# A change to a kernel

A Trainium2 kernel in raw Bass. Each change is traced through the code before it is run; then its result is given, and at the end why.

## The inputs

From the reference program:

~~~python
D_MODEL = 1024
BATCH = 1
SEQ = 256
DEPTH = 1
D_MIX = D_MODEL
GLA_HEADS = 4
GLA_HEAD_V = (D_MIX // 2) // GLA_HEADS
GLA_HEAD_K = GLA_HEAD_V // 2
GLA_GATE_RANK = 16
GLA_GATE_TAU = 16.0
GLA_CHUNK = 64
MOBA_HEADS = 4
MOBA_HEAD_DIM = (D_MIX - GLA_HEADS * GLA_HEAD_V) // MOBA_HEADS
MOBA_BLOCK = 256
MOBA_TOPK = 3
MOBA_QUERY_GROUP = 8
ROPE_THETA = 10000.0
D_FF = -(-8 * D_MODEL // (3 * 256)) * 256
EPS = 1e-6
GLA_QK = GLA_HEADS * GLA_HEAD_K
GLA_V = GLA_HEADS * GLA_HEAD_V
MOBA_W = MOBA_HEADS * MOBA_HEAD_DIM
IN_SIZES = (GLA_QK, GLA_QK, GLA_V, GLA_V, GLA_GATE_RANK, MOBA_W, MOBA_W, MOBA_W)
IN_OFFSETS = tuple(int(o) for o in np.cumsum((0,) + IN_SIZES))
D_IN_PROJ = IN_OFFSETS[-1]
kernel_name = "hymba_gla_moba_hybrid_block"
_drawn_inputs = setup_inputs
def setup_inputs(seed: int = 0) -> dict:
    key = jax.random.key(seed)
    ks = jax.random.split(key, 16)
    f32 = jnp.float32
    nrm = lambda k, shape, fan: jax.random.normal(k, shape, f32) * (fan ** -0.5)
    gain = lambda k, shape: 1.0 + 0.02 * jax.random.normal(k, shape, f32)
    x = jax.random.normal(ks[0], (BATCH, SEQ, D_MODEL), f32)
    offsets = jax.random.randint(ks[1], (BATCH, 1), 0, 1024, dtype=jnp.int32)
    positions = (offsets + jnp.arange(SEQ, dtype=jnp.int32)[None, :]).astype(jnp.int32)
    return {
        "x": x,
        "positions": positions,
        "norm1_gain": gain(ks[2], (DEPTH, D_MODEL)),
        "w_in": nrm(ks[3], (DEPTH, D_MODEL, D_IN_PROJ), D_MODEL),
        "w_gate_up": nrm(ks[4], (DEPTH, GLA_GATE_RANK, GLA_QK), GLA_GATE_RANK),
        "b_gate": 0.1 * jax.random.normal(ks[5], (DEPTH, GLA_QK), f32),
        "gla_out_gain": gain(ks[6], (DEPTH, GLA_HEAD_V)),
        "moba_out_gain": gain(ks[7], (DEPTH, MOBA_HEAD_DIM)),
        "w_out": nrm(ks[8], (DEPTH, D_MIX, D_MODEL), D_MIX),
        "norm2_gain": gain(ks[9], (DEPTH, D_MODEL)),
        "w_ffn_gate": nrm(ks[10], (DEPTH, D_MODEL, D_FF), D_MODEL),
        "w_ffn_up": nrm(ks[11], (DEPTH, D_MODEL, D_FF), D_MODEL),
        "w_ffn_down": nrm(ks[12], (DEPTH, D_FF, D_MODEL), D_FF),
        "final_norm_gain": gain(ks[13], (D_MODEL,)),
    }
def setup_inputs(seed=0):
    import zlib
    import numpy as np
    out = dict(_drawn_inputs(seed))
    spreads = {}
    factors = {'b_gate': 3.565,
     'gla_out_gain': 7.518,
     'moba_out_gain': 4.533,
     'norm2_gain': 4.757,
     'final_norm_gain': 2.75}
    for name, (base, spread) in spreads.items():
        noise = np.random.default_rng([zlib.crc32(name.encode()), seed]).standard_normal(out[name].shape)
        drawn = base * np.exp(spread * noise) if base else spread * noise
        out[name] = __import__('jax').numpy.asarray(drawn.astype(out[name].dtype))
    for name, factor in factors.items():
        out[name] = (out[name] * factor).astype(out[name].dtype)
    return out
~~~

## The kernel

This version passes the check below. Parts that the changes do not touch are left out, as marked.

~~~python
from contextlib import ExitStack
import numpy as np
import concourse.bass as bass
from concourse import mybir
P = 128
SEQ, D = 256, 1024
T = SEQ // P
KC = D // P
HEADS = 4
DV = 128
DK = 64
PAIRS = HEADS // 2
MID = P // 2
RANK = 16
TAU = 16.0
QK = HEADS * DK
W = HEADS * DV
HALF = DV // 2
D_FF = 2816
EPS = 1e-6
ROPE_THETA = 10000.0
GQK, GV, GR, LOW, MQ, MK, MV = np.cumsum([0, 2 * QK, W, W, RANK, W, W]).tolist()
BLOCKS = (GQK, MQ, MK, MV, GV, GR)
FF = 256
PHASES = D_FF // FF
UNIT = 2048
RAW, RING = 3, 6
IN_UNITS, OUT_UNITS = 2 * len(BLOCKS), 4
EARLY = 2
PHASE0 = IN_UNITS + OUT_UNITS
UNITS = PHASE0 + 3 * PHASES
LOOPED = (PHASES - 3) // 2
LOW_COPIES = [P, KC, P // (2 * RANK), RANK]
SCALE = float(DV) ** -0.5
GATE_UP_BANKS = ((0, 3), (2, 3))
X2T_BANKS = (0, 3, 1, 2)
X3_PARTS = ((0, 0, 512), (0, 512, 1024), (1, 0, 512), (1, 512, 768), (1, 768, 1024))
LAST_BANKS = (2, 0)
ROOT_D = float(D) ** -0.5
OUT1_DVE = ((0, 384), (384, 704))
OUT1_ACT = (704, 1024)
MASKED = -3.0e38
PI_BELOW = float(np.nextafter(np.float32(np.pi), np.float32(0)))
MAGIC = 1.5 * 2.0 ** 23
NORM1_ROW, NORM2_ROW, GLA_ROW, MOBA_ROW, GAIN_ROWS = 0, KC, 2 * KC, 2 * KC + 1, 2 * KC + 2
TWO_PI_BITS, TWO_PI_SCALE = 0x6487ED5110B4611A62633145C, 96
def two_pi_parts(n):
    rest, parts = TWO_PI_BITS, []
    for _ in range(n):
        grain = 1 << max(rest.bit_length() - 12, 0)
        part = rest // grain * grain
        parts.append(float(part) / 2.0 ** TWO_PI_SCALE)
        rest -= part
    return parts
def phase_unit(j):
    return PHASE0 + 3 * j - (1 if j else 0)
def fill(u):
    return u // RAW + (1 if u % RAW >= EARLY else 0)
def build_block(nc, x, positions, norm1_gain, w_in, w_gate_up, b_gate, gla_out_gain, moba_out_gain,
                w_out, norm2_gain, w_ffn_gate, w_ffn_up, w_ffn_down, final_norm_gain, inv_freq, out):
    f32, f32r, i32 = mybir.dt.float32, mybir.dt.float32r, mybir.dt.int32
    ALU = mybir.AluOpType
    ACT = mybir.ActivationFunctionType
    AX = mybir.AxisListType
    with ExitStack() as ctx:
        def sb(name, shape, dt=f32):
            return ctx.enter_context(nc.sbuf_tensor(name, [P, *shape], dt))
        def sem(name):
            return ctx.enter_context(nc.semaphore(name))
        acc = ctx.enter_context(nc.psum_tensor("acc", [P, 4, 512], f32))
        aux = ctx.enter_context(nc.psum_tensor("aux", [P, 4, 512], f32))
        raw = sb("raw", [RAW, UNIT])
        w_hi = sb("w_hi", [RING, UNIT], f32r)
        w_lo = sb("w_lo", [RING, UNIT], f32r)
        x_sb = sb("x_sb", [T, D])
        aT_hi = sb("aT_hi", [KC, SEQ], f32r)
        aT_lo = sb("aT_lo", [KC, SEQ], f32r)
        pT_hi = sb("pT_hi", [2, SEQ], f32r)
        pT_lo = sb("pT_lo", [2, SEQ], f32r)
        ident = sb("ident", [P])
        tri_mid = sb("tri_mid", [P], f32r)
# ... lines 82 to 114 left out
        reuse_b = sb("reuse_b", [1024])
        reuse_c = sb("reuse_c", [1536])
        reuse_d = sb("reuse_d", [1024])
        reuse_e = sb("reuse_e", [2048])
        reuse_f = sb("reuse_f", [2048])
        gate_bias = mv[:, 0, W - QK:W]
        rot_tmp = mv[:, :, 0:HEADS * HALF].rearrange("p t (h d) -> p t h d", h=HEADS)
        low_w = w_hi[:, RING - 1, 0:KC * P].rearrange("p (k r w n) -> p k r w n", k=KC, w=2, n=RANK)
        turns_hi = w_lo[:, RING - 2, 0:P]
        pos_i = reuse_c[0:T, 0:P].bitcast(i32)
        pos_rows = reuse_c[0:T, P:2 * P]
        freq_row = reuse_c[0:1, 2 * P:2 * P + HALF]
        freq_col = reuse_c[0:HALF, 3 * P:3 * P + 1]
        freq = acc[:, 3, P:P + HALF]
        warm = w_lo[:, RING - 1, 0:SEQ]
        gain_rows = reuse_d[:, 0:P]
        other_rows = reuse_d[:, P:2 * P]
        gain_f = reuse_a[:, :]
        gqk = reuse_a[:, :].rearrange("p (t n) -> p t n", t=T)
        o_gla = reuse_a[:, :].rearrange("p (t h v) -> p t h v", t=T, h=HEADS)
        soft = reuse_b[:, 0:512].rearrange("p (t n) -> p t n", t=T)
        log_a = reuse_b[:, 512:1024].rearrange("p (t n) -> p t n", t=T)
        log_hi = pT_hi[:, :, :].rearrange("p k s -> p (k s)")
        log_lo = pT_lo[:, :, :].rearrange("p k s -> p (k s)")
        a_gla = reuse_b[:, :].rearrange("p (t h s) -> p t h s", t=T, h=HEADS)
        q_mid, k_mid = (reuse_c[:, 512 * i:512 * i + 512].rearrange("p (t n) -> p t n", t=T) for i in range(2))
        k_end, q_cum = (reuse_c[:, 1024 + QK * i:1024 + QK * (i + 1)] for i in range(2))
        squares = reuse_c[:, 0:1024]
        silu_g = reuse_c[:, 0:512].rearrange("p (t n) -> p t n", t=T)
        hidden = reuse_c[:, 512:1024].rearrange("p (t n) -> p t n", t=T)
        out_sb = reuse_e[:, :].rearrange("p (t n) -> p t n", t=T)
        m_raw = reuse_d[:, :].rearrange("p (t h d) -> p t h d", t=T, h=HEADS)
        o_moba = m_raw
        m_flat = reuse_d[:, :].rearrange("p (t n) -> p t n", t=T)
        m_rot = reuse_e[:, :].rearrange("p (w t h d) -> p w t h d", w=2, t=T, h=HEADS)
        s_0 = reuse_e[:, 0:512].rearrange("p (h k) -> p h k", h=HEADS)
        s_1 = reuse_e[:, 512:1536].rearrange("p (h k) -> p h k", h=HEADS)
        mT = reuse_f[:, :].rearrange("p (w h s) -> p w h s", w=2, h=HEADS)
        probT = reuse_f[:, 0:1536].rearrange("p (b h q) -> p b h q", b=3, h=HEADS)
        silu_r = reuse_f[:, 0:1024].rearrange("p (t h v) -> p t h v", t=T, h=HEADS)
        ang, turns, turns_lo, sin_arg = (reuse_e[:, n * T * HALF:(n + 1) * T * HALF] for n in range(4))
        x_loaded = [sem(f"x_loaded_{part}") for part in ("tile0_left", "tile0_right", "tile1_left", "tile1_right")]
        rows_loaded = sem("rows_loaded")
        norm1_loaded = sem("norm1_loaded")
        low_loaded = sem("low_loaded")
        bias_loaded = sem("bias_loaded")
        first_loaded = [sem(f"first_loaded_{n}") for n in range(4 * EARLY)]
        warm_built = sem("warm_built")
# ... lines 163 to 194 left out
        rstd_ready = sem("rstd_ready")
# ... lines 196 to 225 left out
        moba_in_psum = sem("moba_in_psum")
        update_in_psum = sem("update_in_psum")
        states_ready = sem("states_ready")
        gla_in_psum = sem("gla_in_psum")
        sq_ready = sem("sq_ready")
        silu_r_ready = sem("silu_r_ready")
        heads_ready = sem("heads_ready")
        headsT_in_psum = sem("headsT_in_psum")
        headsT_hi_ready = sem("headsT_hi_ready")
        headsT_lo_ready = sem("headsT_lo_ready")
        mixed_in_psum = sem("mixed_in_psum")
        x2_ready = sem("x2_ready")
        x2T_in_psum = sem("x2T_in_psum")
        x2T_hi_ready = sem("x2T_hi_ready")
        x2T_lo_ready = sem("x2T_lo_ready")
        gu_in_psum = sem("gu_in_psum")
        silu_ready = sem("silu_ready")
        hidden_ready = sem("hidden_ready")
        hiddenT_in_psum = sem("hiddenT_in_psum")
        hiddenT_hi_ready = sem("hiddenT_hi_ready")
        hiddenT_lo_ready = sem("hiddenT_lo_ready")
        down_in_psum = sem("down_in_psum")
        x3_ready = sem("x3_ready")
        x3_sums_ready = sem("x3_sums_ready")
        gained = sem("gained")
        partial_in_psum = sem("partial_in_psum")
        partial_added = sem("partial_added")
        ms_first_ready = sem("ms_first_ready")
        ms_ready = sem("ms_ready")
        out0_left_ready = sem("out0_left_ready")
        out0_right_ready = sem("out0_right_ready")
        out1_by_dve = sem("out1_by_dve")
        out1_right_ready = sem("out1_right_ready")
        block = ctx.enter_context(nc.Block())
        @block.sync
        def _(sp):
            def load_first(n):
                sp.dma_start(raw[:, n // 4, (n % 4) * 512:(n % 4 + 1) * 512],
                             w_in[0, n * P:(n + 1) * P, BLOCKS[0]:BLOCKS[0] + 512]).then_inc(first_loaded[n], 16)
            for n in range(2 * T):
                t, cols = n // 2, slice(n % 2 * 512, n % 2 * 512 + 512)
                sp.dma_start(x_sb[:, t, cols], x[0, t * P:(t + 1) * P, cols]).then_inc(x_loaded[n], 16)
            for n in range(KC):
                load_first(n)
            def load_unit(slot, parts):
                for dst, src in parts:
                    sp.dma_start(dst, src).then_inc(raw_loaded[slot], 16)
            def rows_unit(slot, w, row, n_rows, col, width):
                buf = raw[:, slot, :].rearrange("p (k n) -> p k n", k=n_rows)
                half = n_rows // 2
                load_unit(slot, [(buf[:, h * half:(h + 1) * half, :],
                                  w[row + h * half * P:row + (h + 1) * half * P, col:col + width]
                                  .rearrange("(k p) n -> p k n", p=P)) for h in range(2)])
            def gate_up_unit(slot, j, h):
                buf = raw[:, slot, :].rearrange("p (k w n) -> p k w n", k=4, w=2)
                rows = slice(4 * P * h, 4 * P * (h + 1))
                load_unit(slot, [(buf[:, :, g, :], w[0, rows, bass.ds(j * FF, FF)].rearrange("(k p) n -> p k n", p=P))
                                 for g, w in enumerate((w_ffn_gate, w_ffn_up))])
            def down_unit(slot, j):
                buf = raw[:, slot, :].rearrange("p (k n) -> p k n", k=2)
                load_unit(slot, [(buf[:, k, :], w_ffn_down[0, bass.ds(j * FF + k * P, P), :]) for k in range(2)])
            def raw_free(u):
                if isinstance(u, int) and u < RAW + EARLY:
                    sp.wait_ge(first_lo_ready, 4 * (u - RAW + 1))
                else:
                    sp.wait_ge(lo_ready, u - RAW - EARLY + 1)
# ... lines 292 to 294 left out
            for row, n_rows, src in ((NORM2_ROW, KC, norm2_gain.rearrange("l (k p) -> (l k) p", p=P)),
                                     (GLA_ROW, 1, gla_out_gain), (MOBA_ROW, 1, moba_out_gain)):
                sp.dma_start(other_rows[row - KC:row - KC + n_rows, :], src).then_inc(rows_loaded, 16)
            sp.wait_ge(up_zeroed, 1)
            for n in range(2):
# ... lines 300 to 308 left out
            def ffn_units(j, u, slot, with_down=True):
                for h in range(2):
                    raw_free(u + h)
                    gate_up_unit((slot + h) % RAW, j, h)
                if with_down:
                    raw_free(u + 2)
                    down_unit((slot + 2) % RAW, j - 1)
# ... lines 316 to 325 left out
            for ready, n, t, (lo, hi) in ((out0_left_ready, 1, 0, (0, 512)), (out0_right_ready, 1, 0, (512, D)),
                                          (out1_by_dve, 1, 1, OUT1_DVE[0]), (out1_by_dve, 2, 1, OUT1_DVE[1])):
                sp.wait_ge(ready, n)
                sp.dma_start(out[0, t * P:(t + 1) * P, lo:hi], out_sb[:, t, lo:hi]).then_inc(out_stored, 16)
            sp.wait_ge(out_stored, 16 * 5)
        @block.gpsimd
        def _(pool):
            n_seq = [0]
            def then(ins):
                n_seq[0] += 1
                ins.then_inc(pool_seq, 1)
                pool.wait_ge(pool_seq, n_seq[0])
# ... lines 338 to 366 left out
            def wide_rstd(norm, t):
                pool.wait_ge(ss_ready, norm * T + t + 1)
                then(nc.gpsimd.tensor_scalar(ms[:, norm, t:t + 1], ss[:, norm, t:t + 1], 1.0 / D, EPS, ALU.mult, ALU.add))
                nc.gpsimd.tensor_tensor(rstd[:, norm, t:t + 1], ms[:, norm, t:t + 1], minus_half[:, 0:1],
                                        ALU.pow).then_inc(rstd_ready, 1)
# ... lines 372 to 397 left out
        def _(pe):
            def product(dst, k, t, right_hi, right_lo, first, last, left_hi=aT_hi, left_lo=aT_lo):
                tok = slice(t * P, (t + 1) * P)
                nc.tensor.matmul(dst, left_hi[:, k, tok], right_hi, start=first, stop=False)
                nc.tensor.matmul(dst, left_hi[:, k, tok], right_lo, start=False, stop=False)
                return nc.tensor.matmul(dst, left_lo[:, k, tok], right_hi, start=False, stop=last)
            def unit_ready(u):
                pe.wait_ge(hi_ready, u - EARLY + 1)
                pe.wait_ge(lo_ready, u - EARLY + 1)
            def weights(slot, width, k, lo=0, hi=None):
                hi = width if hi is None else hi
                return (w_hi[:, slot, k * width + lo:k * width + hi], w_lo[:, slot, k * width + lo:k * width + hi])
            def warm_up(n):
                for _ in range(n):
                    nc.tensor.matmul(acc[:, 2, 0:SEQ], warm[:, 0:P], warm, start=True, stop=True)
# ... lines 413 to 419 left out
            def x_transposed(t, banks):
                for bank in banks:
                    for k in (2 * bank, 2 * bank + 1):
                        last = nc.tensor.transpose(aux[:, bank, (k % 2) * SEQ + t * P:(k % 2) * SEQ + (t + 1) * P],
                                                   x_sb[:, t, k * P:(k + 1) * P], ident[:, :])
                    if t == T - 1:
                        last.then_inc(xT_in_psum, 1)
# ... lines 427 to 459 left out
            def other_gains():
                pe.wait_ge(gains_ready, 1)
                pe.wait_ge(rows_loaded, 48)
                nc.tensor.transpose(aux[:, 3, 0:GAIN_ROWS - KC], other_rows[0:GAIN_ROWS - KC, :],
                                    ident[0:GAIN_ROWS - KC, 0:GAIN_ROWS - KC]).then_inc(gains_in_psum, 1)
            def gate_low():
                pe.wait_ge(low_hi_ready, 1)
                pe.wait_ge(low_lo_ready, 1)
                pe.wait_ge(xT_hi_ready, KC)
                pe.wait_ge(xT_lo_ready, KC)
                for k in range(KC):
                    left = w_hi[:, RING - 1, k * P:(k + 1) * P]
                    nc.tensor.matmul(aux[:, 2, 0:SEQ], left, aT_hi[:, k, :], start=k == 0, stop=False)
                    last = nc.tensor.matmul(aux[:, 2, 0:SEQ], left, aT_lo[:, k, :], start=False, stop=k == KC - 1)
                last.then_inc(low_in_psum, 1)
# ... lines 475 to 489 left out
            def transposes(bank, blocks):
                for n, src in enumerate(blocks):
                    last = nc.tensor.transpose(aux[:, bank, n * P:(n + 1) * P], src, ident[:, :])
                return last
            def logits():
                pe.wait_ge(lowT_ready, 1)
                pe.wait_ge(up_loaded, 32)
                for t in range(T):
                    last = nc.tensor.matmul(aux[:, 1, t * QK:(t + 1) * QK], lowT[:, t * P:(t + 1) * P], w_up[:, :], start=True, stop=True)
                last.then_inc(logits_in_psum, 1)
            def cumulate():
                pe.wait_ge(log_a_ready, 1)
                pe.wait_ge(consts_built, 1)
                nc.tensor.matmul(aux[:, 2, :], tri_mid[:, :], log_hi, start=True, stop=False)
                nc.tensor.matmul(aux[:, 2, :], tri_mid[:, :], log_lo, start=False, stop=True)
                for t, tri in enumerate((tri_rest, tri_cum)):
                    cols = slice(t * QK, (t + 1) * QK)
                    nc.tensor.matmul(aux[:, 3, cols], tri[:, :], log_hi[:, cols], start=True, stop=False)
                    last = nc.tensor.matmul(aux[:, 3, cols], tri[:, :], log_lo[:, cols], start=False, stop=True)
                last.then_inc(cum_in_psum, 1)
            def gla_transposed():
                pe.wait_ge(gla_ops_ready, 3)
                for bank, src in ((1, q_mid), (2, k_mid)):
                    transposes(bank, [src[:, t, pair * P:(pair + 1) * P] for pair in range(PAIRS)
                                      for t in range(T)]).then_inc(glaT_in_psum, 1)
                transposes(0, [q_cum[:, pair * P:(pair + 1) * P] for pair in range(PAIRS)]).then_inc(glaT_in_psum, 1)
            def moba_transposed(which):
                pe.wait_ge(rotated, which + 1)
                if which == 0:
                    pe.wait_ge(glaT_by_act, 3)
                else:
                    pe.wait_ge(mT_by_act, 1)
                    pe.wait_ge(mT_by_dve, 1)
                for n, bank in enumerate((3, 0)):
                    transposes(bank, [m_rot[:, which, t, h, :] for h in (2 * n, 2 * n + 1)
                                      for t in range(T)]).then_inc(mT_in_psum, 1)
            def gla_scores():
                pe.wait_ge(glaT_by_act, 2)
                pe.wait_ge(glaT_by_dve, 1)
                for t in range(T):
                    tok = slice(t * P, (t + 1) * P)
                    for pair in range(PAIRS):
                        col = (t * PAIRS + pair) * P
                        for par in range(2):
                            rows = slice(par * DK, (par + 1) * DK)
                            last = nc.tensor.matmul(aux[:, 1 + par, col:col + P], kiT[rows, pair, tok],
                                                    qdT[rows, pair, par, tok], start=True, stop=True)
                last.then_inc(a_in_psum, 1)
# ... lines 538 to 550 left out
            def probs_transposed():
                pe.wait_ge(probs_ready, 2)
                for bank, (s, k) in enumerate(((s_0, 0), (s_1, 0), (s_1, P))):
                    transposes(bank, [s[:, h, k:k + P] for h in range(HEADS)]).then_inc(probT_in_psum, 1)
            def moba_outputs():
                pe.wait_ge(probT_by_act, 2)
                pe.wait_ge(probT_by_dve, 1)
                pe.wait_ge(block_ready, 8)
                for t, bank in ((0, 3), (1, 0)):
                    for h in range(HEADS):
                        for k in range(t + 1):
                            last = nc.tensor.matmul(aux[:, bank, h * DV:(h + 1) * DV], probT[:, t + k, h, :],
                                                    mv[:, k, h * DV:(h + 1) * DV], start=k == 0, stop=k == t)
                    last.then_inc(moba_in_psum, 1)
            def gla_updates():
                pe.wait_ge(block_ready, 10)
                pe.wait_ge(gla_ops_ready, 4)
                for pair in range(PAIRS):
                    for par in range(2):
                        h, rows = 2 * pair + par, slice(par * DK, (par + 1) * DK)
                        cols = slice(h * DV, (h + 1) * DV)
                        last = nc.tensor.matmul(aux[rows, 1, cols], k_end[:, h * DK:(h + 1) * DK], gv[:, 0, cols],
                                                start=True, stop=True)
                last.then_inc(update_in_psum, 1)
            def gla_outputs():
                pe.wait_ge(a_ready, 2)
                pe.wait_ge(states_ready, 2)
                for t in range(T):
                    for h in range(HEADS):
                        cols = slice(h * DV, (h + 1) * DV)
                        last = nc.tensor.matmul(aux[:, 1 + t, cols], a_gla[:, t, h, :], gv[:, t, cols],
                                                start=True, stop=t == 0)
                        if t:
                            last = nc.tensor.matmul(aux[:, 1 + t, cols], qcT[:, h // 2, :], state[:, h, :],
                                                    start=False, stop=True)
                    last.then_inc(gla_in_psum, 1)
            def heads_transposed(group, banks):
                for t, bank in enumerate(banks):
                    n = 2 * group + t
                    pe.wait_ge(heads_ready, n + 1)
                    o = (o_moba, o_gla)[group]
                    transposes(bank, [o[:, t, h, :] for h in range(HEADS)]).then_inc(headsT_in_psum, 1)
            def out_product(t, group, n):
                for k in range(4):
                    u = IN_UNITS + 2 * group + k // 2
                    last = product(acc[:, 2 * t + n, :], group * HEADS + k, t,
                                   *weights(u % RING, D, k % 2, 512 * n, 512 * n + 512),
                                   group == 0 and k == 0, group == 1 and k == 3)
                    if t == 1 and n == 1 and k % 2:
                        last.then_inc(unit_used, 1)
                if group == 1 and not (t == 1 and n == 1):
                    last.then_inc(mixed_in_psum, 1)
            def x2_transposed(part):
                t, n = part // 2, part % 2
                pe.wait_ge(x2_ready, part + 1)
                transposes(X2T_BANKS[part], [x_sb[:, t, k * P:(k + 1) * P]
                                             for k in range(4 * n, 4 * n + 4)]).then_inc(x2T_in_psum, 1)
            def gate_up(slot, h, t, parity, midway=None):
                for k in range(4):
                    last = product(aux[:, GATE_UP_BANKS[parity][t], :], 4 * h + k, t, *weights(slot, 512, k),
                                   h == 0 and k == 0, h == 1 and k == 3)
                    if k == 1 and midway is not None:
                        midway()
                if t == 1:
                    last.then_inc(unit_used, 1)
                elif h == 1:
                    last.then_inc(gu_in_psum, 1)
            def hidden_transposed(j):
                pe.wait_ge(hidden_ready, j * 2)
                if not isinstance(j, int) or j > 1:
                    pe.wait_ge(hiddenT_hi_ready, j - 1)
                    pe.wait_ge(hiddenT_lo_ready, j - 1)
                transposes(1, [hidden[:, t, k * P:(k + 1) * P] for k in range(2)
                               for t in range(T)]).then_inc(hiddenT_in_psum, 1)
            def down_part(slot, t, lo_col, hi_col, first=False, last=False, ks=(0, 1), stop=False):
                left = (aT_hi, aT_lo) if last else (pT_hi, pT_lo)
                n = lo_col // 512
                for k in ks:
                    ins = product(acc[:, 2 * t + n, lo_col - 512 * n:hi_col - 512 * n], k, t,
                                  *weights(slot, D, k, lo_col, hi_col), first and k == 0, (last or stop) and k == 1, *left)
                return ins
            def hiddenT_ready(j):
                pe.wait_ge(hiddenT_hi_ready, j)
                pe.wait_ge(hiddenT_lo_ready, j)
            def down(slot, j, first=False):
                hiddenT_ready(j)
                for t in range(T):
                    for n in range(2):
                        last = down_part(slot, t, 512 * n, 512 * n + 512, first)
                last.then_inc(unit_used, 1)
            def gate_up_phase(j, u, slot, parity):
                unit_ready(u)
                gate_up(slot % RING, 0, 0, parity)
                hidden_transposed(j)
                gate_up(slot % RING, 0, 1, parity)
                unit_ready(u + 1)
                for t in range(T):
                    gate_up((slot + 1) % RING, 1, t, parity)
            def ffn_phase(j, u, slot, parity, first=False):
                gate_up_phase(j, u, slot, parity)
                unit_ready(u + 2)
                down((slot + 2) % RING, j, first=first)
            midway = {2: [logits], 6: [lambda: moba_transposed(0)], 7: [lambda: moba_transposed(1)],
                      9: [probs_transposed], 10: [gla_updates], 11: [lambda: heads_transposed(0, (3, 0)), gla_outputs]}
            after = {3: [cumulate], 4: [gla_transposed], 6: [gla_scores], 7: [moba_scores], 9: [moba_outputs]}
            for k in range(KC):
                first_row(k)
            gate_low()
            other_gains()
            for u in range(EARLY, IN_UNITS):
                in_unit(u, midway.get(u, ()))
                for step in after.get(u, ()):
                    step()
            for t in range(T):
                pe.wait_ge(headsT_hi_ready, t + 1)
                pe.wait_ge(headsT_lo_ready, t + 1)
                pe.wait_ge(block_ready, 10) if t == 0 else pe.wait_ge(silu_r_ready, 2)
                for n in range(2):
                    if t == 0 and n == 0:
                        unit_ready(IN_UNITS + 1)
                    if t == 1 and n == 1:
                        heads_transposed(1, (1, 2))
                    out_product(t, 0, n)
            unit_ready(IN_UNITS + 3)
            for t in range(T):
                pe.wait_ge(headsT_hi_ready, 2 + t + 1)
                pe.wait_ge(headsT_lo_ready, 2 + t + 1)
                for n in range(2):
                    out_product(t, 1, n)
                    if 2 * t + n > 0:
                        x2_transposed(2 * t + n - 1)
            for t in range(T):
                pe.wait_ge(x2T_hi_ready, (t + 1) * KC)
                pe.wait_ge(x2T_lo_ready, (t + 1) * KC)
                for h in range(2):
                    unit_ready(PHASE0 + h)
                    gate_up((PHASE0 + h) % RING, h, t, 0, (lambda: x2_transposed(3)) if t == 0 and h == 0 else None)
            ffn_phase(1, phase_unit(1), phase_unit(1), 1, first=True)
            with pe.Fori(0, LOOPED) as i:
                for a in range(2):
                    ffn_phase(i * 2 + (2 + a), i * 6 + phase_unit(2 + a), phase_unit(2 + a), a)
            j, u = PHASES - 1, phase_unit(PHASES - 1)
            gate_up_phase(j, u, u, j % 2)
            before, final = (u + 2) % RING, (UNITS - 1) % RING
            unit_ready(u + 2)
            hiddenT_ready(j)
            down_part(before, 0, 0, 512)
            down_part(before, 0, 512, D, ks=(0,))
            hidden_transposed(PHASES)
            down_part(before, 0, 512, D, ks=(1,))
            down_part(before, 1, 0, 512)
            unit_ready(UNITS - 1)
            hiddenT_ready(PHASES)
            for t, lo, hi in X3_PARTS[:2]:
                down_part(final, t, lo, hi, last=True).then_inc(down_in_psum, 1)
            down_part(before, 1, 512, D, stop=True).then_inc(partial_in_psum, 1)
            down_part(final, *X3_PARTS[2], last=True).then_inc(down_in_psum, 1)
            for bank, (t, lo, hi) in zip(LAST_BANKS, X3_PARTS[3:]):
                for k in range(2):
                    last = product(aux[:, bank, 0:hi - lo], k, t, *weights(final, D, k, lo, hi), k == 0, k == 1, aT_hi, aT_lo)
                last.then_inc(down_in_psum, 1)
        @block.scalar
        def _(act):
            n_seq = [0]
            def then(ins):
                n_seq[0] += 1
                ins.then_inc(act_seq, 1)
                act.wait_ge(act_seq, n_seq[0])
# ... lines 719 to 722 left out
            def split_as(slot, fills, used=None):
                act.wait_ge(raw_loaded[slot % RAW], fills * 32)
                if used is not None:
                    act.wait_ge(unit_used, used)
                nc.scalar.copy(w_hi[:, slot % RING, :], raw[:, slot % RAW, :]).then_inc(hi_ready, 1)
            def split(u):
                split_as(u, fill(u), u - RING + 1 if u >= RING else None)
            def sum_squares(norm, t):
                nc.scalar.activation(reuse_f[:, t * D:(t + 1) * D], x_sb[:, t, :], ACT.Square,
                                     accum_out=ss[:, norm, t:t + 1]).then_inc(ss_ready, 1)
            def take_block(b, dst):
                for t in range(T):
                    if t == 0:
                        act.wait_ge(tile0_in_psum, b + 1)
                    else:
                        act.wait_ge(unit_used, 2 * b + 2)
                    act.wait_ge(rstd_ready, t + 1)
                    nc.scalar.activation(dst[:, t], acc[:, 2 * (b % 2) + t, :], ACT.Copy,
                                         scale=rstd[:, 0, t:t + 1]).then_inc(block_ready, 1)
            def take_xT(chunks):
                for k in chunks:
                    act.wait_ge(xT_in_psum, k // 2 + 1)
                    nc.scalar.mul(aT_hi[:, k, :], aux[:, k // 2, (k % 2) * SEQ:(k % 2 + 1) * SEQ],
                                  gains[:, NORM1_ROW + k:NORM1_ROW + k + 1]).then_inc(xT_hi_ready, 1)
            def split_first(n):
                act.wait_ge(first_loaded[n], 16)
                cols = slice((n % 4) * 512, (n % 4 + 1) * 512)
                nc.scalar.copy(w_hi[:, n // 4, cols], raw[:, n // 4, cols]).then_inc(first_hi_ready, 1)
            act.wait_ge(gains_ready, 1)
            take_xT((0, 1))
# ... lines 753 to 756 left out
            act.wait_ge(low_loaded, 16)
            nc.scalar.copy(low_w[:, :, :, 0, :], low_raw[:, :, :].unsqueeze(2).to_broadcast(LOW_COPIES)).then_inc(low_hi_ready, 1)
            split(2)
            for t in range(T):
# ... lines 761 to 778 left out
            nc.scalar.activation(reuse_c[:, 512:1024], aux[:, 2, :], ACT.Exp, scale=-1.0)
            nc.scalar.activation(reuse_c[:, 1024:1536], aux[:, 3, :], ACT.Exp).then_inc(cum_exp_ready, 1)
            split(6)
            split(7)
            take_block(1, m_flat)
            split(8)
            act.wait_ge(glaT_in_psum, 1)
            nc.scalar.copy(qdT[0:DK, :, 0, :], aux[0:DK, 1, :].rearrange("p (a s) -> p a s", a=PAIRS)).then_inc(glaT_by_act, 1)
            act.wait_ge(glaT_in_psum, 2)
            nc.scalar.copy(kiT[:, :, :], aux[:, 2, :].rearrange("p (a s) -> p a s", a=PAIRS)).then_inc(glaT_by_act, 1)
            act.wait_ge(glaT_in_psum, 3)
            nc.scalar.copy(qcT[:, :, :], aux[:, 0, 0:PAIRS * P].rearrange("p (a s) -> p a s", a=PAIRS)).then_inc(glaT_by_act, 1)
            split(9)
            act.wait_ge(rotated, 1)
            take_block(2, m_flat)
            act.wait_ge(mT_in_psum, 1)
            nc.scalar.copy(mT[:, 0, 0:2, :], aux[:, 3, :].rearrange("p (h s) -> p h s", h=2)).then_inc(mT_by_act, 1)
            split(10)
            split(11)
            act.wait_ge(rotated, 2)
            act.wait_ge(mT_in_psum, 3)
            nc.scalar.copy(mT[:, 1, 0:2, :], aux[:, 3, :].rearrange("p (h s) -> p h s", h=2)).then_inc(mT_by_act, 1)
            split(12)
            take_block(3, mv)
# ... lines 803 to 811 left out
            for b in range(2):
                act.wait_ge(probT_in_psum, b + 1)
                nc.scalar.copy(probT[:, b, :, :], aux[:, b, :].rearrange("p (h q) -> p h q", h=HEADS)).then_inc(probT_by_act, 1)
            split(14)
            take_block(4, gv)
# ... lines 817 to 821 left out
            def take_headsT(group, banks):
                row = (MOBA_ROW, GLA_ROW)[group]
                base = group * HEADS
                for t, bank in enumerate(banks):
                    act.wait_ge(headsT_in_psum, 2 * group + t + 1)
                    nc.scalar.mul(aT_hi[:, base:base + HEADS, t * P:(t + 1) * P],
                                  aux[:, bank, :].rearrange("p (h q) -> p h q", h=HEADS),
                                  gains[:, row:row + 1]).then_inc(headsT_hi_ready, 1)
            def take_r(t):
                nc.scalar.activation(silu_r[:, t, :, :], acc[:, 2 + t, :].rearrange("p (h v) -> p h v", h=HEADS), ACT.Silu,
                                     scale=rstd[:, 0, t:t + 1]).then_inc(silu_r_ready, 1)
# ... lines 833 to 843 left out
            def take_x2T(t):
                for k in range(KC):
                    act.wait_ge(x2T_in_psum, 2 * t + k // 4 + 1)
                    nc.scalar.mul(aT_hi[:, k, t * P:(t + 1) * P], aux[:, X2T_BANKS[2 * t + k // 4], (k % 4) * P:(k % 4 + 1) * P],
                                  gains[:, NORM2_ROW + k:NORM2_ROW + k + 1]).then_inc(x2T_hi_ready, 1)
            def take_gate(j, u, parity):
                for t in range(T):
                    if t == 0:
                        act.wait_ge(gu_in_psum, j + 1)
                    else:
                        act.wait_ge(unit_used, u + 2)
                    if isinstance(j, int):
                        act.wait_ge(rstd_ready, T + t + 1)
                    nc.scalar.activation(silu_g[:, t, :], aux[:, GATE_UP_BANKS[parity][t], 0:FF], ACT.Silu,
                                         scale=rstd[:, 1, t:t + 1]).then_inc(silu_ready, 1)
            split(18)
            split(19)
            take_x2T(0)
            sum_squares(1, 0)
            take_x2T(1)
            sum_squares(1, 1)
            split(20)
            take_gate(0, PHASE0, 0)
            def take_hiddenT(dst):
                nc.scalar.copy(dst, aux[:, 1, :].rearrange("p (k s) -> p k s", k=2)).then_inc(hiddenT_hi_ready, 1)
            def ffn_phase(j, u, fills, slot, parity, n_units=3):
                act.wait_ge(hiddenT_in_psum, j)
                act.wait_ge(unit_used, u)
                take_hiddenT(pT_hi[:, :, :])
                for n in range(n_units):
                    split_as(slot + 3 + n, fills + (1 if (slot + n) % RAW >= EARLY else 0), u + (n + 4 - RING))
                take_gate(j, u, parity)
            ffn_phase(1, phase_unit(1), fill(phase_unit(2) + 1), phase_unit(1), 1)
            with act.Fori(0, LOOPED) as i:
                for a in range(2):
                    ffn_phase(i * 2 + (2 + a), i * 6 + phase_unit(2 + a), i * 2 + fill(phase_unit(3 + a) + 1),
                              phase_unit(2 + a), a)
            ffn_phase(PHASES - 1, phase_unit(PHASES - 1), fill(phase_unit(PHASES) + 1), phase_unit(PHASES - 1),
                      (PHASES - 1) % 2, n_units=1)
            act.wait_ge(hiddenT_in_psum, PHASES)
            take_hiddenT(aT_hi[:, 0:2, :])
            def x3_squares(n):
                t, lo, hi = X3_PARTS[n]
                act.wait_ge(x3_ready, n + 1)
                nc.scalar.activation(reuse_f[:, t * D + lo:t * D + hi], x_sb[:, t, lo:hi], ACT.Square, scale=ROOT_D,
                                     accum_out=ss_f[:, n:n + 1]).then_inc(x3_sums_ready, 1)
            for n in range(2):
                x3_squares(n)
            act.wait_ge(rstd_ready, 2 * T + 1)
            act.wait_ge(gained, 1)
            nc.scalar.mul(out_sb[:, 0, 0:512], out_sb[:, 0, 0:512], rstd[:, 2, 0:1]).then_inc(out0_left_ready, 1)
            for n in range(2, 5):
                x3_squares(n)
            act.wait_ge(rstd_ready, 2 * T + 2)
            act.wait_ge(gained, 5)
            lo, hi = OUT1_ACT
            nc.scalar.mul(out_sb[:, 1, lo:hi], out_sb[:, 1, lo:hi], rstd[:, 2, 1:2]).then_inc(out1_right_ready, 1)
            act.wait_ge(out1_right_ready, 1)
            act.dma_start(out[0, P:SEQ, lo:hi], out_sb[:, 1, lo:hi]).then_inc(out_stored, 16)
        @block.vector
        def _(dve):
            n_seq = [0]
            def then(ins):
                n_seq[0] += 1
                ins.then_inc(dve_seq, 1)
                dve.wait_ge(dve_seq, n_seq[0])
            def split(u, slot=None):
                slot = u if slot is None else slot
                dve.wait_ge(hi_ready, u - EARLY + 1)
                nc.vector.tensor_tensor(w_lo[:, slot % RING, :], raw[:, slot % RAW, :],
                                        w_hi[:, slot % RING, :].bitcast(f32), ALU.subtract).then_inc(lo_ready, 1)
            def lo_of_scaled(out_lo, src, gain, hi):
                return nc.vector.scalar_tensor_tensor(out=out_lo, in0=src, scalar=gain, in1=hi.bitcast(f32),
                                                      op0=ALU.mult, op1=ALU.subtract)
            def take_xT(chunks):
                for k in chunks:
                    dve.wait_ge(xT_hi_ready, k // 2 * 2 + 2)
                    lo_of_scaled(aT_lo[:, k, :], aux[:, k // 2, (k % 2) * SEQ:(k % 2 + 1) * SEQ],
                                 gains[:, NORM1_ROW + k:NORM1_ROW + k + 1], aT_hi[:, k, :]).then_inc(xT_lo_ready, 1)
            def split_first(n):
                slot, cols = n // 4, slice((n % 4) * 512, (n % 4 + 1) * 512)
                if n:
                    dve.wait_ge(first_hi_ready, n)
                else:
                    dve.wait_ge(first_loaded[0], 16)
                    nc.vector.tensor_copy(w_hi[:, 0, cols], raw[:, 0, cols]).then_inc(row0_hi_ready, 1)
                    dve.wait_ge(row0_hi_ready, 1)
                nc.vector.tensor_tensor(w_lo[:, slot, cols], raw[:, slot, cols], w_hi[:, slot, cols].bitcast(f32),
                                        ALU.subtract).then_inc(first_lo_ready, 1)
# ... lines 933 to 947 left out
            def nearest_turns():
                then(nc.vector.tensor_scalar(turns, ang, 1.0 / (2.0 * np.pi), MAGIC, ALU.mult, ALU.add))
                then(nc.vector.tensor_scalar(turns, turns, -MAGIC, None, ALU.add))
            def take_off(n, part):
                then(nc.vector.scalar_tensor_tensor(out=ang, in0=n, scalar=-part, in1=ang, op0=ALU.mult, op1=ALU.add))
# ... lines 953 to 1052 left out
            def head_squares(group):
                dve.wait_ge(sq_ready, 2 * group + 2)
                then(nc.vector.reduce_sum(ss_h[:, group, :], squares.rearrange("p (c v) -> p c v", v=DV), AX.X))
            def normed(group, t, bank, dst):
                factor = rstd_h[:, group, t * HEADS:(t + 1) * HEADS].unsqueeze(2).to_broadcast([P, HEADS, DV])
                return nc.vector.tensor_tensor(dst, aux[:, bank, :].rearrange("p (h v) -> p h v", h=HEADS), factor, ALU.mult)
# ... lines 1059 to 1065 left out
            for par in range(2):
                rows = slice(par * DK, (par + 1) * DK)
                own = (aux[rows, 1, :], state[rows, :, :].rearrange("p h v -> p (h v)"))
                src, dst = (v.rearrange("p (a e v) -> p a e v", a=PAIRS, e=2)[:, :, par, :] for v in own)
                nc.vector.tensor_copy(dst, src).then_inc(states_ready, 1)
            dve.wait_ge(rstd_h_ready, 1)
            for t, bank in ((0, 3), (1, 0)):
# ... lines 1073 to 1075 left out
            def take_headsT(group, banks):
                row = (MOBA_ROW, GLA_ROW)[group]
                base = group * HEADS
                for t, bank in enumerate(banks):
                    dve.wait_ge(headsT_hi_ready, 2 * group + t + 1)
                    dst = slice(base, base + HEADS), slice(t * P, (t + 1) * P)
                    lo_of_scaled(aT_lo[:, dst[0], dst[1]], aux[:, bank, :].rearrange("p (h q) -> p h q", h=HEADS),
                                 gains[:, row:row + 1], aT_hi[:, dst[0], dst[1]]).then_inc(headsT_lo_ready, 1)
            take_headsT(0, (3, 0))
            head_squares(1)
# ... lines 1086 to 1094 left out
            def residual(t, n, ready):
                cols = slice(512 * n, 512 * n + 512)
                nc.vector.tensor_tensor(x_sb[:, t, cols], acc[:, 2 * t + n, :], x_sb[:, t, cols], ALU.add).then_inc(ready, 1)
            def take_x2T(t):
                for k in range(KC):
                    dve.wait_ge(x2T_hi_ready, t * KC + k // 4 * 4 + 4)
                    tok = slice(t * P, (t + 1) * P)
                    lo_of_scaled(aT_lo[:, k, tok], aux[:, X2T_BANKS[2 * t + k // 4], (k % 4) * P:(k % 4 + 1) * P],
                                 gains[:, NORM2_ROW + k:NORM2_ROW + k + 1], aT_hi[:, k, tok]).then_inc(x2T_lo_ready, 1)
            for n in range(2):
                dve.wait_ge(mixed_in_psum, n + 1)
                residual(0, n, x2_ready)
            split(18)
            dve.wait_ge(mixed_in_psum, 3)
            residual(1, 0, x2_ready)
            take_x2T(0)
            dve.wait_ge(unit_used, PHASE0)
            residual(1, 1, x2_ready)
            take_x2T(1)
            split(19)
            split(20)
            def take_up(j, parity):
                for t in range(T):
                    dve.wait_ge(silu_ready, j * 2 + (t + 1))
                    nc.vector.scalar_tensor_tensor(out=hidden[:, t, :], in0=aux[:, GATE_UP_BANKS[parity][t], FF:2 * FF],
                                                   scalar=rstd[:, 1, t:t + 1], in1=silu_g[:, t, :],
                                                   op0=ALU.mult, op1=ALU.mult).then_inc(hidden_ready, 1)
            def take_hiddenT(j, hi, lo):
                dve.wait_ge(hiddenT_hi_ready, j)
                nc.vector.tensor_tensor(lo, aux[:, 1, :].rearrange("p (k s) -> p k s", k=2), hi.bitcast(f32),
                                        ALU.subtract).then_inc(hiddenT_lo_ready, 1)
            def ffn_phase(j, u, slot, parity, n_units=3):
                take_hiddenT(j, pT_hi[:, :, :], pT_lo[:, :, :])
                for n in range(n_units):
                    split(u + 3 + n, slot + 3 + n)
                take_up(j, parity)
            take_up(0, 0)
            ffn_phase(1, phase_unit(1), phase_unit(1), 1)
            with dve.Fori(0, LOOPED) as i:
                for a in range(2):
                    ffn_phase(i * 2 + (2 + a), i * 6 + phase_unit(2 + a), phase_unit(2 + a), a)
            ffn_phase(PHASES - 1, phase_unit(PHASES - 1), phase_unit(PHASES - 1), (PHASES - 1) % 2, n_units=1)
            take_hiddenT(PHASES, aT_hi[:, 0:2, :], aT_lo[:, 0:2, :])
            def x3_part(n):
                t, lo, hi = X3_PARTS[n]
                dve.wait_ge(down_in_psum, n + 1)
                if n < 3:
                    residual(t, lo // 512, x3_ready)
                else:
                    dve.wait_ge(partial_added, 1)
                    nc.vector.tensor_tensor(x_sb[:, t, lo:hi], aux[:, LAST_BANKS[n - 3], 0:hi - lo], x_sb[:, t, lo:hi],
                                            ALU.add).then_inc(x3_ready, 1)
            def gain_part(n):
                t, lo, hi = X3_PARTS[n]
                dve.wait_ge(x3_ready, n + 1)
                nc.vector.tensor_tensor(out_sb[:, t, lo:hi], x_sb[:, t, lo:hi], gain_f[:, lo:hi], ALU.mult).then_inc(gained, 1)
            dve.wait_ge(gain_f_loaded, 16)
            for n in range(2):
                x3_part(n)
                gain_part(n)
            dve.wait_ge(partial_in_psum, 1)
# ... lines 1156 to 1170 left out
            dve.wait_ge(gained, 4)
            for lo, hi in OUT1_DVE:
                nc.vector.tensor_scalar(out_sb[:, 1, lo:hi], out_sb[:, 1, lo:hi], rstd[:, 2, 1:2], None,
                                        ALU.mult).then_inc(out1_by_dve, 1)
_INS = ["x", "positions", "norm1_gain", "w_in", "w_gate_up", "b_gate", "gla_out_gain", "moba_out_gain", "w_out",
        "norm2_gain", "w_ffn_gate", "w_ffn_up", "w_ffn_down", "final_norm_gain"]
def kernel(**inputs):
# ... lines 1178 to 1184 left out
    args = [nc.dram_tensor(f"in_{name}", a.shape, _mybir.dt.from_np(a.dtype), kind="ExternalInput").ap()
            for name, a in arrays.items()]
    out = nc.dram_tensor("out", (1, SEQ, D), _mybir.dt.float32, kind="ExternalOutput").ap()
# ... lines 1188 to 1191 left out
~~~

## The check

Each version is built for the chip and then run in the instruction-level simulator with its race detector on. The run must end, and the outputs must be finite and agree with the reference within bounds. A version can fail by a data race, a semaphore race, a deadlock, NaN or inf, wrong values, a read of memory that it has not written, or a refusal by the build. The simulator fills memory that was never written with NaN and refuses most reads of bytes that still belong to an earlier tile. The race detector takes semaphore waits and drains, with what follows from them, as order. Queue order serves between TensorE's matmuls and transposes, except in the row-tile case below; on another engine it does not order a compute instruction's write after an earlier compute instruction's read, whatever the distance. It also counts as data races, when nothing orders them, two engines on one PSUM bank and 32-partition quadrant, reads included; two matmuls from different row tiles of one tiling mode into one bank and quadrant; and two Pool instructions in which different Q7 cores both read or both write the same 16 partitions, the cores being counted from each operand's start partition. A wait on an engine's compute instruction covers its earlier compute instructions. Most reads of SBUF or PSUM bytes last written under another tensor's name are refused, padding included.

## Change 1, to the kernel above

~~~diff
--- before.py
+++ after.py
@@ -32,7 +32,9 @@
 LOOPED = (PHASES - 3) // 2
 LOW_COPIES = [P, KC, P // (2 * RANK), RANK]
 SCALE = float(DV) ** -0.5
-GATE_UP_BANKS = ((0, 3), (2, 3))
+GATE_UP_BANKS = ((0, 3), (2, 1))
+SQUARE = 32
+QUADS = 4
 X2T_BANKS = (0, 3, 1, 2)
 X3_PARTS = ((0, 0, 512), (0, 512, 1024), (1, 0, 512), (1, 512, 768), (1, 768, 1024))
 LAST_BANKS = (2, 0)
@@ -141,6 +143,7 @@
         k_end, q_cum = (reuse_c[:, 1024 + QK * i:1024 + QK * (i + 1)] for i in range(2))
         squares = reuse_c[:, 0:1024]
         silu_g = reuse_c[:, 0:512].rearrange("p (t n) -> p t n", t=T)
+        hiddenT = reuse_c[:, 1024:1536]
         hidden = reuse_c[:, 512:1024].rearrange("p (t n) -> p t n", t=T)
         out_sb = reuse_e[:, :].rearrange("p (t n) -> p t n", t=T)
         m_raw = reuse_d[:, :].rearrange("p (t h d) -> p t h d", t=T, h=HEADS)
@@ -241,6 +244,7 @@
         gu_in_psum = sem("gu_in_psum")
         silu_ready = sem("silu_ready")
         hidden_ready = sem("hidden_ready")
+        hiddenT_built = sem("hiddenT_built")
         hiddenT_in_psum = sem("hiddenT_in_psum")
         hiddenT_hi_ready = sem("hiddenT_hi_ready")
         hiddenT_lo_ready = sem("hiddenT_lo_ready")
@@ -615,11 +619,8 @@
                     last.then_inc(unit_used, 1)
                 elif h == 1:
                     last.then_inc(gu_in_psum, 1)
-            def hidden_transposed(j):
-                pe.wait_ge(hidden_ready, j * 2)
-                if not isinstance(j, int) or j > 1:
-                    pe.wait_ge(hiddenT_hi_ready, j - 1)
-                    pe.wait_ge(hiddenT_lo_ready, j - 1)
+            def last_hidden_transposed():
+                pe.wait_ge(hidden_ready, PHASES * 2)
                 transposes(1, [hidden[:, t, k * P:(k + 1) * P] for k in range(2)
                                for t in range(T)]).then_inc(hiddenT_in_psum, 1)
             def down_part(slot, t, lo_col, hi_col, first=False, last=False, ks=(0, 1), stop=False):
@@ -638,16 +639,13 @@
                     for n in range(2):
                         last = down_part(slot, t, 512 * n, 512 * n + 512, first)
                 last.then_inc(unit_used, 1)
-            def gate_up_phase(j, u, slot, parity):
-                unit_ready(u)
-                gate_up(slot % RING, 0, 0, parity)
-                hidden_transposed(j)
-                gate_up(slot % RING, 0, 1, parity)
-                unit_ready(u + 1)
-                for t in range(T):
-                    gate_up((slot + 1) % RING, 1, t, parity)
+            def gate_up_phase(u, slot, parity):
+                for h in range(2):
+                    unit_ready(u + h)
+                    for t in range(T):
+                        gate_up((slot + h) % RING, h, t, parity)
             def ffn_phase(j, u, slot, parity, first=False):
-                gate_up_phase(j, u, slot, parity)
+                gate_up_phase(u, slot, parity)
                 unit_ready(u + 2)
                 down((slot + 2) % RING, j, first=first)
             midway = {2: [logits], 6: [lambda: moba_transposed(0)], 7: [lambda: moba_transposed(1)],
@@ -690,13 +688,13 @@
                 for a in range(2):
                     ffn_phase(i * 2 + (2 + a), i * 6 + phase_unit(2 + a), phase_unit(2 + a), a)
             j, u = PHASES - 1, phase_unit(PHASES - 1)
-            gate_up_phase(j, u, u, j % 2)
+            gate_up_phase(u, u, j % 2)
             before, final = (u + 2) % RING, (UNITS - 1) % RING
             unit_ready(u + 2)
             hiddenT_ready(j)
             down_part(before, 0, 0, 512)
             down_part(before, 0, 512, D, ks=(0,))
-            hidden_transposed(PHASES)
+            last_hidden_transposed()
             down_part(before, 0, 512, D, ks=(1,))
             down_part(before, 1, 0, 512)
             unit_ready(UNITS - 1)
@@ -864,12 +862,12 @@
             sum_squares(1, 1)
             split(20)
             take_gate(0, PHASE0, 0)
-            def take_hiddenT(dst):
-                nc.scalar.copy(dst, aux[:, 1, :].rearrange("p (k s) -> p k s", k=2)).then_inc(hiddenT_hi_ready, 1)
+            def take_hiddenT(dst, src):
+                nc.scalar.copy(dst, src.rearrange("p (k s) -> p k s", k=2)).then_inc(hiddenT_hi_ready, 1)
             def ffn_phase(j, u, fills, slot, parity, n_units=3):
-                act.wait_ge(hiddenT_in_psum, j)
+                act.wait_ge(hiddenT_built, j)
                 act.wait_ge(unit_used, u)
-                take_hiddenT(pT_hi[:, :, :])
+                take_hiddenT(pT_hi[:, :, :], hiddenT)
                 for n in range(n_units):
                     split_as(slot + 3 + n, fills + (1 if (slot + n) % RAW >= EARLY else 0), u + (n + 4 - RING))
                 take_gate(j, u, parity)
@@ -880,8 +878,8 @@
                               phase_unit(2 + a), a)
             ffn_phase(PHASES - 1, phase_unit(PHASES - 1), fill(phase_unit(PHASES) + 1), phase_unit(PHASES - 1),
                       (PHASES - 1) % 2, n_units=1)
-            act.wait_ge(hiddenT_in_psum, PHASES)
-            take_hiddenT(aT_hi[:, 0:2, :])
+            act.wait_ge(hiddenT_in_psum, 1)
+            take_hiddenT(aT_hi[:, 0:2, :], aux[:, 1, :])
             def x3_squares(n):
                 t, lo, hi = X3_PARTS[n]
                 act.wait_ge(x3_ready, n + 1)
@@ -1119,12 +1117,22 @@
                     nc.vector.scalar_tensor_tensor(out=hidden[:, t, :], in0=aux[:, GATE_UP_BANKS[parity][t], FF:2 * FF],
                                                    scalar=rstd[:, 1, t:t + 1], in1=silu_g[:, t, :],
                                                    op0=ALU.mult, op1=ALU.mult).then_inc(hidden_ready, 1)
-            def take_hiddenT(j, hi, lo):
+            def build_hiddenT(j):
+                dve.wait_ge(hidden_ready, j * 2)
+                rows = hidden.rearrange("p t (k c i) -> p t k c i", k=2, c=QUADS)
+                cols = hiddenT.rearrange("p (k t g i) -> p t k g i", k=2, t=T, g=QUADS)
+                for g in range(QUADS):
+                    for c in range(QUADS):
+                        last = nc.vector.transpose(cols[SQUARE * c:SQUARE * (c + 1), :, :, g, :],
+                                                   rows[SQUARE * g:SQUARE * (g + 1), :, :, c, :])
+                last.then_inc(hiddenT_built, 1)
+            def take_hiddenT(j, hi, lo, src):
                 dve.wait_ge(hiddenT_hi_ready, j)
-                nc.vector.tensor_tensor(lo, aux[:, 1, :].rearrange("p (k s) -> p k s", k=2), hi.bitcast(f32),
+                nc.vector.tensor_tensor(lo, src.rearrange("p (k s) -> p k s", k=2), hi.bitcast(f32),
                                         ALU.subtract).then_inc(hiddenT_lo_ready, 1)
             def ffn_phase(j, u, slot, parity, n_units=3):
-                take_hiddenT(j, pT_hi[:, :, :], pT_lo[:, :, :])
+                build_hiddenT(j)
+                take_hiddenT(j, pT_hi[:, :, :], pT_lo[:, :, :], hiddenT)
                 for n in range(n_units):
                     split(u + 3 + n, slot + 3 + n)
                 take_up(j, parity)
@@ -1134,7 +1142,7 @@
                 for a in range(2):
                     ffn_phase(i * 2 + (2 + a), i * 6 + phase_unit(2 + a), phase_unit(2 + a), a)
             ffn_phase(PHASES - 1, phase_unit(PHASES - 1), phase_unit(PHASES - 1), (PHASES - 1) % 2, n_units=1)
-            take_hiddenT(PHASES, aT_hi[:, 0:2, :], aT_lo[:, 0:2, :])
+            take_hiddenT(PHASES, aT_hi[:, 0:2, :], aT_lo[:, 0:2, :], aux[:, 1, :])
             def x3_part(n):
                 t, lo, hi = X3_PARTS[n]
                 dve.wait_ge(down_in_psum, n + 1)
~~~

### Trace

1. Hunks in order.
- `GATE_UP_BANKS` parity 1 goes from aux banks (2, 3) to (2, 1). New constants are `SQUARE`=32 and `QUADS`=4.
- `hiddenT` is a view of reuse_c[:, 1024:1536], beside `silu_g` (0:512) and `hidden` (512:1024).
- `hiddenT_built` is a new semaphore.
- PE: `hidden_transposed(j)` and its waits on hidden_ready, hiddenT_hi_ready and hiddenT_lo_ready go. Only `last_hidden_transposed` stays, into aux bank 1. `gate_up_phase` becomes plain h, t loops.
- ACT: `take_hiddenT` takes a source. Phases wait on hiddenT_built, and the last copy waits for hiddenT_in_psum 1.
- DVE: `build_hiddenT` issues 16 transposes of 32-partition pieces. `take_hiddenT` takes a source.

2. Is the block arithmetic right? The PE version put `hidden[:, t, k*P:(k+1)*P]` transposed at column (k*T+t)*128, so element [p', k*256+t*128+token] = hidden[token, t, k*128+p'].
In the new code, rows[32g+q, t, k, c, i] is hidden[32g+q, t, k*128+32c+i]. A 32x32 transpose of each (t, k) block puts it at cols[32c+i, t, k, g, q], which is partition 32c+i, column k*256+t*128+32g+q. For g=1, c=2, t=1, k=0, q=3, i=5, token 35 and feature 69 land at partition 69, column 163 = 128+35. That matches, and the 16 (g, c) pairs cover all 128 partitions and 512 columns once.

3. Are the operands legal? Each side is [32, 2, 2, 32] fp32 in SBUF, starting on partition 0, 32, 64 or 96. The source steps are 256, 128, 1 and the destination steps are 128, 256, 1: three free dimensions, with partitions from dim 0 only. The Trainium skill describes the vector transpose as independent 32x32 blocks written to SBUF, which is how four blocks per instruction are used here. Its hang rule concerns instructions with two SBUF tensor inputs in different quadrants. The transpose has one input, and the subtract's inputs both start at partition 0. The skill gives no dtype limit for this path, nor a statement about a multi-dimensional pattern, so a little builder doubt stays.

4. Who owned reuse_c[1024:1536] before phase 1? `k_end` and `q_cum`, read by PE in `gla_updates` and `gla_transposed`. DVE waits `mixed_in_psum` and `unit_used, PHASE0`, both incremented by later PE matmuls, and a wait covers an engine's earlier instructions. `squares` ends at column 1024. The ACT exponentials there precede the PE reads through the operands made from them. The tensor name is reuse_c throughout, and all 512 columns are written before ACT's first copy.

5. Do the DVE instructions order themselves? Phase 1: `build_hiddenT(1)` waits hidden_ready 2, both increments coming from `take_up(0)`, so the reads of `hidden` follow the writes. The subtract reads `hiddenT` after hiddenT_hi_ready 1, which ACT increments after hiddenT_built 1, which the sixteenth transpose carries. The earlier fifteen are covered.
Next `take_up(1)` overwrites `hidden`: the same chain has already shown the transposes complete.
Phase 2 overwrites `hiddenT`, which the phase 1 subtract read. Queue order would not serve here. `build_hiddenT(2)` waits hidden_ready 4, incremented by `take_up(1)`, issued after that subtract, so its completion is included. ACT's read of `hiddenT` is closed by hiddenT_hi_ready 1. A middle trip, j=6, waits 12 by the same pattern, and j=10 waits 20.

6. `silu_g`: ACT's `take_gate(j)` overwrites what `take_up(j-1)` read. ACT first waits `hiddenT_built, j`, and DVE reached that increment only after waiting hidden_ready 2j. This link replaces the one through PE.

7. The removed PE waits: is an aux bank overwritten before its readers finish? Phase 1 writes banks 2 and 1. Both held x2 transposes (X2T parts 3 and 2). PE waited x2T_hi_ready and x2T_lo_ready 16 in phase 0's t=1 pass, so all readers are done.
Phase 2 writes 0 and 3, which phase 0's gate and up reads used. `down(.., 1)` before it waits hiddenT_hi_ready 1, behind hiddenT_built 1, behind hidden_ready 2, meaning `take_up(0)` done; its silu_ready waits put ACT's reads earlier.
Phase 3 writes 2 and 1: `down` of phase 2 proves hidden_ready 4, so `take_up(1)` is finished. Phase 10 writes 0 and 3: phase 9's down proves hidden_ready 18, so `take_up(8)` is done. The old shared bank 3 would have needed more, but the parities are now disjoint.

8. Same-time bank conflicts: while ACT and DVE read phase j's pair, PE writes only the other pair or acc. Within phase j, PE's t=1 matmuls use a bank different from t=0, which ACT reads after gu_in_psum. ACT at t=1 and DVE at t=0 are also on different banks. ACT's t=1 wait, `unit_used, u + 2`, follows the final t=1 matmul. Each accumulation has its own bank, so its start flag clears no other open group.

9. The tail. Phase 10 has parity 0. `last_hidden_transposed` writes bank 1, last read by `take_up(9)`, and waits hidden_ready 22, equal to 11 take_ups of 2. hiddenT_in_psum is now incremented exactly once, and ACT waits 1. hiddenT_hi_ready reaches 10 in phases plus 1, so 11, matching DVE's and PE's waits for PHASES. aT_hi[:, 0:2] is overwritten after that increment, which covers PE's earlier gate_up reads. `LAST_BANKS` 2 and 0 are past hidden_ready 22 too.

10. pT buffers: ACT still waits `unit_used, u`, which includes the previous down; DVE writes pT_lo after ACT's increment. Cycle check for phase j: DVE's `build_hiddenT(j)` needs only `take_up(j-1)`; ACT needs hiddenT_built j and phase j-1's units; PE's gate_up needs splits from phase j-1, and its down needs hiddenT j. No arrow returns. The splits in phase j wait at most unit_used u. hiddenT_built has only DVE increments, so no wait can be met by another engine's.

11. Some lines are left out (ACT 833 to 843, DVE 1156 to 1170, parts of in_unit); the verdict does not lean on them. No fault emerged. The riskiest new access is the overwrite of `hiddenT` after DVE's own subtract, closed by `dve.wait_ge(hidden_ready, j * 2)`; the fp32 multi-block transpose leaves the remaining doubt. The forecast is a pass.

Verdict before the run: it passes the check (chance of passing: 84 in 100).

### Result

The version passed the check. It also gave the right result on a Trainium2 chip.

## Why change 1 passed

A near version failed with a data race:

~~~text
PsumBankConflict: PSUM bank conflict (core 0): Activation READ(aux) and the earlier PE WRITE(aux) both use PSUM bank 7, partitions 0-31, and nothing orders them: the earlier instruction is PE instruction #622 and engine Activation is only synchronized with PE instructions through #603.
Prior Instruction I-1059 :  PE Matmult out=[dt.float32@aux_set+1536:[[2048, 128], [1, 512]]] in=[dt.float32r@w_hi_set+1024:[[12288, 128], [1, 512]], dt.float32r@aT_hi_set+640:[[2048, 128], [1, 128]]] start_tensor_calc=False stop_tensor_calc=False tile_size=(128, 128) tile_position=(0, 0) 
[cut]
~~~

From that version to this one:

~~~diff
--- before.py
+++ after.py
@@ -33,5 +33,5 @@
 LOW_COPIES = [P, KC, P // (2 * RANK), RANK]
 SCALE = float(DV) ** -0.5
-GATE_UP_BANKS = ((0, 3), (2, 3))
+GATE_UP_BANKS = ((0, 3), (2, 1))
 SQUARE = 32
 QUADS = 4
~~~

The riskiest spot is the removal of `hidden_transposed(j)`. It sat between the t=0 and t=1 matmuls of a phase's first half, and its `pe.wait_ge(hidden_ready, j * 2)` held PE until `take_up` of phase j-1 had finished. Only that protected aux bank 3, shared by both parities in the kernel before the change.

With the wait gone, disjoint pairs do the work: `GATE_UP_BANKS = ((0, 3), (2, 1))`. Reuse of one pair two phases later is ordered by `hiddenT_ready` in the intervening `down`.

The near version kept `((0, 3), (2, 3))`. Its PE write at aux offset 1536 is aux bank 3 (PSUM bank 7). The operands, `w_hi` offset 1024 and `aT_hi` offset 640, give ring slot 0, k=2, t=1. From #603, 12 matmuls of t=0 and 6 of t=1 precede the nineteenth, #622, which fits phase 1 straight after phase 0. The ACT read is likely `take_gate(0, PHASE0, 0)` at t=1, ordered only behind `unit_used` 18, phase 0's last matmul.

The rule is in the message, and the PSUM page agrees: two engines on one bank and quadrant collide. For this version the chip result was right; the near version on a chip: not run.

The trace in hindsight. The forecast was right. Steps 7 and 8 decided it: the removed waits were set against each aux bank's last readers, and "the parities are now disjoint" is the property whose absence broke the near version. Step 2's sample recounts to partition 69, column 163; step 9's counts of 22 and 11 hold. Step 4's remark about the exponentials rests on left-out lines that make `k_end` and `q_cum`. Step 3's doubt about the fp32 multi-block transpose is settled by the build, the simulator pass and the right result on the chip.

To carry over. When a block removed from an engine's stream contained a wait, list every PSUM bank that the wait protected and find, for each, either a disjoint bank or another wait that covers the last reader on the other engines.
